# A change to a kernel

A Trainium2 kernel in Tile for eight cores. Each change is traced through the code before it is run; then its result is given, and at the end why.

## The inputs

From the reference program:

~~~python
D_MODEL = 1024
BATCH = 1
SEQ = 512
DEPTH = 2
N_A_LAYERS = DEPTH // 2
N_B_LAYERS = DEPTH - N_A_LAYERS
HEAD_DIM = 64
A_HEADS = D_MODEL // HEAD_DIM
A_WIDTH = A_HEADS * HEAD_DIM
B_WINDOWS = (128, 512, 2048)
B_DILATIONS = (1, 4, 16)
B_GROUPS = len(B_DILATIONS)
B_HEADS_PER_GROUP = D_MODEL // (2 * HEAD_DIM)
B_HEADS = B_GROUPS * B_HEADS_PER_GROUP
B_WIDTH = B_HEADS * HEAD_DIM
B_OUT_WIDTH = B_HEADS_PER_GROUP * HEAD_DIM
BLOCK = 128
NUM_BUCKETS = 32
MAX_DISTANCE = 2048
N_GROUPS = 4
EXPERTS_PER_GROUP = 4
N_EXPERTS = N_GROUPS * EXPERTS_PER_GROUP
TOP_K = 2
D_EXPERT = D_MODEL // 2
EPS = 1e-6
NEG = -1e30
SCALE = HEAD_DIM ** -0.5
kernel_name = "fox_dilated_yoco_hmoe"
_drawn_inputs = setup_float32
def setup_float32(seed: int = 0) -> dict:
    key = jax.random.key(0)
    ks = jax.random.split(key, 24)
    f32 = jnp.float32
    def nrm(k, shape, scale):
        return scale * jax.random.normal(k, shape, f32)
    def gain(k, shape):
        return 1.0 + 0.05 * jax.random.normal(k, shape, f32)
    res = (2 * DEPTH) ** -0.5
    return {
        "x": jax.random.normal(ks[0], (BATCH, SEQ, D_MODEL), f32),
        "a_norm": gain(ks[1], (N_A_LAYERS, D_MODEL)),
        "a_w_in": nrm(ks[2], (N_A_LAYERS, D_MODEL, 3 * A_WIDTH + A_HEADS), D_MODEL ** -0.5),
        "a_b_f": 2.0 + 0.5 * jax.random.normal(ks[3], (N_A_LAYERS, A_HEADS), f32),
        "a_q_gain": gain(ks[4], (N_A_LAYERS, HEAD_DIM)),
        "a_k_gain": gain(ks[5], (N_A_LAYERS, HEAD_DIM)),
        "a_w_out": nrm(ks[6], (N_A_LAYERS, A_WIDTH, D_MODEL), A_WIDTH ** -0.5 * res),
        "kv_norm": gain(ks[7], (D_MODEL,)),
        "kv_w": nrm(ks[8], (D_MODEL, 2 * B_WIDTH), D_MODEL ** -0.5),
        "kv_k_gain": gain(ks[9], (HEAD_DIM,)),
        "rel_bias": nrm(ks[10], (NUM_BUCKETS, B_HEADS), 0.5),
        "b_norm": gain(ks[11], (N_B_LAYERS, D_MODEL)),
        "b_w_q": nrm(ks[12], (N_B_LAYERS, D_MODEL, B_WIDTH), D_MODEL ** -0.5),
        "b_q_gain": gain(ks[13], (N_B_LAYERS, HEAD_DIM)),
        "b_w_out": nrm(ks[14], (N_B_LAYERS, B_OUT_WIDTH, D_MODEL), B_OUT_WIDTH ** -0.5 * res),
        "ffn_norm": gain(ks[15], (DEPTH, D_MODEL)),
        "moe_w_group": nrm(ks[16], (DEPTH, D_MODEL, N_GROUPS), D_MODEL ** -0.5),
        "moe_b_group": nrm(ks[17], (DEPTH, N_GROUPS), 0.01),
        "moe_w_expert": nrm(ks[18], (DEPTH, D_MODEL, N_EXPERTS), D_MODEL ** -0.5),
        "moe_b_expert": nrm(ks[19], (DEPTH, N_EXPERTS), 0.01),
        "moe_w_gate": nrm(ks[20], (DEPTH, N_EXPERTS, D_MODEL, D_EXPERT), D_MODEL ** -0.5),
        "moe_w_up": nrm(ks[21], (DEPTH, N_EXPERTS, D_MODEL, D_EXPERT), D_MODEL ** -0.5),
        "moe_w_down": nrm(ks[22], (DEPTH, N_EXPERTS, D_EXPERT, D_MODEL), D_EXPERT ** -0.5 * res),
    }
def setup_float32(seed=0):
    import zlib
    import numpy as np
    out = dict(_drawn_inputs(seed))
    spreads = {}
    factors = {'a_q_gain': 4.479,
     'a_k_gain': 3.84,
     'kv_norm': 6.537,
     'kv_k_gain': 8.0,
     'b_norm': 7.496,
     'b_q_gain': 8.0,
     'moe_b_group': 6.325,
     'moe_b_expert': 7.592}
    for name, (base, spread) in spreads.items():
        noise = np.random.default_rng([zlib.crc32(name.encode()), seed]).standard_normal(out[name].shape)
        drawn = base * np.exp(spread * noise) if base else spread * noise
        out[name] = __import__('jax').numpy.asarray(drawn.astype(out[name].dtype))
    for name, factor in factors.items():
        out[name] = (out[name] * factor).astype(out[name].dtype)
    return out
def setup_inputs():
    return {k: jnp.asarray(v).astype(jnp.bfloat16) for k, v in setup_float32(0).items()}
~~~

## The kernel

This version passes the check below. Parts that the changes do not touch are left out, as marked.

~~~python
import math
from contextlib import ExitStack
import numpy as np
import ml_dtypes
from concourse import mybir, bass
F32 = mybir.dt.float32
F16 = mybir.dt.float16
BF = mybir.dt.bfloat16
ACT = mybir.ActivationFunctionType
OP = mybir.AluOpType
AX = mybir.AxisListType
G8 = [list(range(8))]
S = 512
D = 1024
EPS = 1e-6
NEG = -1e30
CAP = 96
BROW = {"0q": (0, 384, 0, False), "0k": (384, 384, 0, True), "1q": (768, 256, 1, False),
        "1k": (1024, 256, 1, True), "2q": (1280, 256, 2, False), "2k": (1536, 256, 2, True)}
BL = 1792
PIECES = ((0, 128), (128, 256), (256, 384), (384, 512))
CHUNKS = [h * 4 + j for j in range(4) for h in range(2)]
def input_shard_spec():
    e8 = (None, ("core_a", "core_b", "hbm"), None, None)
    return {"moe_w_gate": e8, "moe_w_up": e8, "moe_w_down": e8}
def _bucket(dist):
    d = np.maximum(dist, 16).astype(np.float32)
    large = 16 + (np.log(d / np.float32(16)) / np.float32(math.log(2048 / 16)) * np.float32(16)).astype(np.int32)
    large = np.minimum(large, 31)
    return np.where(dist < 16, dist, large)
def _consts():
# ... lines 32 to 41 left out
    iota = np.tile(r[None, :].astype(np.float32), (128, 1))
    oh = np.zeros((33, BL), np.float32)
    def rows(o, n, g, delta):
        step = (1, 4, 4)[g]
        ok = (delta >= 0) & ((delta <= 128) if g < 2 else (delta % 4 == 0))
        bk = np.where(ok, _bucket(np.maximum(delta, 0) * step), 32)
        oh[bk, o + np.arange(n)] = 1.0
    for name, (o, n, g, up) in BROW.items():
        m = np.arange(n)
        rows(o, n, g, m - 127 if up else n - 129 - m if g == 0 else 127 - m)
    qr = np.tile(np.array([-64.0, -1.0, 0.0])[:, None], (1, 2 * S)).astype(np.float16)
    return dict(idb=idn.astype(bf), idh=idn.astype(np.float16), cb=cb, iota=iota.astype(np.float16), oh=oh.astype(bf),
                cf=np.concatenate([tri_in, pair, idn], axis=1), qr=qr)
def kernel(tc, ins, outs):
# ... lines 56 to 59 left out
    SYNC = mybir.DependencyInfo(mybir.DependencyClass.Sync, mybir.DependencyReason.DATA)
    NOSYNC = mybir.DependencyInfo(mybir.DependencyClass.NoSync, mybir.DependencyReason.DATA)
    def after(d, *ups):
        for u in ups:
            tc.add_manual_dep(d.ins, u.ins.name, SYNC, reason="pace")
        return d
    with ExitStack() as es:
        sb = es.enter_context(tc.sbuf_pool(name="sb", bufs=1))
        wk = es.enter_context(tc.sbuf_pool(name="wk", bufs=2))
        ps = es.enter_context(tc.psum_pool(name="ps", bufs=1))
        dr = es.enter_context(tc.tile_pool(name="dr", bufs=1, space=bass.MemoryType.DRAM))
        def mmt(shape, dt=F32, name="mm"):
            return ps.tile(shape, dt, tag="mm", bufs=5, name=name)
        def tpt(shape, dt, name="tp"):
            return ps.tile(shape, dt, tag="tp", bufs=2, name=name)
        def act_t(shape, dt=F32, name="ac"):
            return ps.tile(shape, dt, tag="ac", bufs=1, name=name)
        V, A, T, P_, SP = nc.vector, nc.scalar, nc.tensor, nc.gpsimd, nc.sync
        ET = mybir.EngineType
        inorder = {ET.PE, ET.Activation, ET.DVE}
        A.preload_act_table_set("natural_log_exp_and_others")
        xt = sb.tile([128, 4, D], BF, tag="p8", name="xt")
        nrm = sb.tile([28, 128], BF, name="nrm")
        idbt = sb.tile([128, 128], BF, name="idbt")
        identb = idbt[:]
        SP.dma_start(out=idbt[:], in_=cd["idb"][:, :])
        for t in range(4):
            (SP if t > 1 else A).dma_start(out=xt[:, t], in_=x_d[t * 128:(t + 1) * 128, :])
            if t == 0:
                A.dma_start(out=nrm[0:8, :], in_=ins["a_norm"][0].rearrange("(k p) -> k p", p=128))
        wa = sb.tile([128, 8, 386], BF, tag="w9", name="wa")
        win = ins["a_w_in"][0].rearrange("(k p) e -> p k e", p=128)
        cb = sb.tile([128, 640], BF, name="cb")
        cf = sb.tile([128, 384], F32, name="cf")
# ... lines 94 to 98 left out
        identt = sb.tile([128, 128], F16, name="identt")
        ident = identt[:]
        SP.dma_start(out=identt[:], in_=cd["idh"][:, :])
        def bcast(src, n, name):
            t = sb.tile([128, n], BF, name=name)
            P_.dma_start(out=t[:], in_=src.partition_broadcast(128))
            return t
        epsb = sb.tile([128, 1], F32, name="epsb")
        P_.memset(epsb[:], EPS)
        onesf = sb.tile([128, 128], F32, name="onesf")
        P_.memset(onesf[:], 1.0)
        bfb = bcast(ins["a_b_f"][0, bass.ds(pid * 2, 2)], 2, "bfb")
        ones64 = sb.tile([128, 64], F16, name="ones64")
        P_.memset(ones64[:], 1.0)
        cumx = sb.tile([128, 4, 2, 3], F16, name="cumx")
        P_.memset(cumx[:], 1.0)
        nmx = sb.tile([128, 4, 2, 3], F16, name="nmx")
# ... lines 116 to 123 left out
        qa = sb.tile([67, 2, S], F16, name="qa")
        ka = sb.tile([67, 2, S], F16, name="ka")
        SP.dma_start(out=qa[64:67].rearrange("p h s -> p (h s)"), in_=cd["qr"][:, :])
        iotat = sb.tile([128, 128], F16, name="iotat")
        iota = iotat[:]
        rel = sb.tile([33, 3], BF, name="rel")
        P_.memset(rel[32:33, :], NEG)
        P_.dma_start(out=rel[0:32, :].unsqueeze(2), in_=ins["rel_bias"].rearrange("b (g h) -> b g h", g=3)[:, :, bass.ds(pid, 1)])
        relb = sb.tile([33, 3, 128], BF, name="relb")
        P_.tensor_copy(relb[:], rel[:].unsqueeze(2).to_broadcast([33, 3, 128]))
        brow = sb.tile([128, BL], BF, tag="hA", name="brow")
        oh = sb.tile([33, BL], BF, tag="hB", name="oh")
        P_.dma_start(out=oh[:], in_=cd["oh"][:, :])
        xloc = sb.tile([128, 512], BF, name="xloc")
# ... lines 138 to 140 left out
        fng = [sb.tile([128, 512], BF, name=f"fng{l}") for l in range(2)]
        rbias = [sb.tile([64, 20], BF, name=f"rb{l}") for l in range(2)]
        wr = [sb.tile([128, 8, 20], BF, name=f"wr{l}") for l in range(2)]
        def load_route(l, *ups):
            for h in range(2):
                after(SP.dma_start(out=fng[l][h * 64:(h + 1) * 64, :], in_=ins["ffn_norm"][l, h * 512:(h + 1) * 512].partition_broadcast(64)), *ups)
            after(SP.dma_start(out=rbias[l][:, 0:4], in_=ins["moe_b_group"][l].partition_broadcast(64)), *ups)
            after(SP.dma_start(out=rbias[l][:, 4:20], in_=ins["moe_b_expert"][l].partition_broadcast(64)), *ups)
            after(SP.dma_start(out=wr[l][:, :, 0:4], in_=ins["moe_w_group"][l].rearrange("(k p) e -> p k e", p=128)), *ups)
            after(SP.dma_start(out=wr[l][:, :, 4:20], in_=ins["moe_w_expert"][l].rearrange("(k p) e -> p k e", p=128)), *ups)
        load_route(0)
        wao = sb.tile([128, 8, D], BF, tag="r16", name="wao")
        SP.dma_start(out=wao[:], in_=ins["a_w_out"][0].rearrange("(k p) e -> p k e", p=128))
        W = {}
        def load_w(l, nm, e, *ups, parts=1, which=None):
            src = ins["moe_w_" + nm]
            n = 4 if nm == "down" else 8
            if (l, nm, e) not in W:
                W[l, nm, e] = sb.tile([128, n, D if nm == "down" else 512], BF, tag=f"w_{nm}{e}", name=f"w_{nm}{l}{e}")
            m = n // parts
            for i in which or range(parts):
                after(SP.dma_start(out=W[l, nm, e][:, i * m:(i + 1) * m], in_=src[l, e].rearrange("(k p) f -> p k f", p=128)[:, i * m:(i + 1) * m]), *ups)
        load_w(0, "gate", 0)
        load_w(0, "up", 0)
        wkv = sb.tile([128, 8, 576], BF, tag="w9", name="wkv")
        bq_v = ins["b_w_q"][0].rearrange("(k p) e -> p k e", p=128)
        kv_v = ins["kv_w"][:].rearrange("(k p) e -> p k e", p=128)
        def load_kv(parts, *ups):
            for i in parts:
                g = i % 3
                o, src, off = ((g * 128, bq_v, 0), (g * 128 + 64, kv_v, 0), (384 + g * 64, kv_v, 1536))[i // 3]
                after(SP.dma_start(out=wkv[:, :, o:o + 64], in_=src[:, :, bass.ds(pid * 64 + g * 512 + off, 64)]), *ups)
        def lnexp_rsqrt(out, in_, scale, tmp):
            A.activation(tmp, in_, ACT.Ln, bias=epsb[0:in_.shape[0], :], scale=scale)
            A.activation(out, tmp, ACT.Exp, scale=-0.5)
        oT = sb.tile([128, 8, 64], F16, name="oT")
        ng = sb.tile([128, 28], F32, name="ng")
        xT = sb.tile([128, 8, S], F16, tag="x8", name="xT")
        ssx = sb.tile([128, 4], F32, name="ssx")
        rx = sb.tile([128, 4], F32, name="rx")
        ec = sb.tile([128, 4], F32, name="ec")
        dg = sb.tile([128, 4, 128], BF, name="dg")
        v = sb.tile([128, 4, 128], F16, name="v")
        lfp = sb.tile([128, 4, 2], F32, name="lfp")
        P_.memset(lfp[:], 0.0)
        gq = sb.tile([128, 2], F32, name="gq")
        def row_sq(pp, name):
            sq = wk.tile([128, S], BF, tag="sq", name=name + "sq")
            A.activation(sq[:], pp[:], ACT.Square)
            return sq
        def row_sum(sq, extra, name):
            ssp = tpt([128, S], F32, name + "ss")
            if extra is not None:
                T.matmul(ssp[:], onesb, extra, start=True, stop=False)
            T.matmul(ssp[:], blkb, sq[:], start=extra is None, stop=True)
            return ssp
        def row_rs(ssp, half, eps, name):
            cs = slice(half * 256, half * 256 + 256)
            rk = wk.tile([128, 256], F32, tag="rk", bufs=4, name=name + "rk")
            A.activation(rk[:], ssp[:, cs], ACT.Ln, bias=epsb[:] if eps else 0.0, scale=1.0 / 64)
            A.activation(rk[:], rk[:], ACT.Exp, scale=-0.5)
            return rk
        def rs_pair(ssp, name, between):
            rk = {}
            for half in (1, 0):
                cs = slice(half * 256, half * 256 + 256)
                rk[half] = wk.tile([128, 256], F32, tag="rk", bufs=4, name=name + "rk")
                A.activation(rk[half][:], ssp[:, cs], ACT.Ln, scale=1.0 / 64)
            between()
            for half in (1, 0):
                A.activation(rk[half][:], rk[half][:], ACT.Exp, scale=-0.5)
            return rk
        def halves():
            for half in range(2):
                yield half, slice(half * 256, half * 256 + 256)
        def dummy(n, rhs, lhs=None):
            pp = tpt([128, S], F32, "warm")
            ops = [T.matmul(pp[:], ident if lhs is None else lhs, rhs, start=True, stop=True) for i in range(n)]
            return ops[0]
        with tc.manual_schedule(engines=inorder):
            idle = sb.tile([128, 512], BF, tag="t_u", name="idle")
            V.memset(idle[:], 0.0)
            dummy(5, idle[:], idle[:, 0:128])
            ng_ps = act_t([128, 28], BF, "ng_ps")
            T.transpose(ng_ps[:, 0:8], nrm[0:8, :], identb[0:8, 0:8])
            V.tensor_copy(ng[:, 0:8], ng_ps[:, 0:8])
            xps = []
            for t in range(4):
                xps.append(mmt([128, 8, 128], BF, "xtp"))
                for k in range(8):
                    T.transpose(xps[t][:, k], xt[:, t, k * 128:(k + 1) * 128], identb)
            dummy(5, idle[:], idle[:, 0:128])
            def square_x(t):
                junk = wk.tile([128, D], BF, tag="junk", bufs=1, name="junk")
                A.activation(junk[:], xt[:, t], ACT.Square, accum_out=ssx[:, t:t + 1])
# ... lines 236 to 242 left out
            square_x(3)
            pk, pv, pq = (mmt([128, S], F32, n) for n in ("pk", "pv", "pq"))
            fp = act_t([128, 4, 2], F32, "fp")
            for k in range(8):
                T.matmul(pk[:], wa[:, k, 128:256], xT[:, k], start=(k == 0), stop=(k == 7))
# ... lines 248 to 254 left out
            zf = sb.tile([128, 4, 2], F32, name="zf")
# ... lines 256 to 258 left out
            za = sb.tile([128, 8], F32, name="za")
            V.scalar_tensor_tensor(za[:], zflat, -1.0, zflat, OP.mult, OP.min)
            ze = sb.tile([128, 8], F32, name="ze")
            A.activation(ze[:], za[:], ACT.Exp)
            A.activation(ze[:], ze[:], ACT.Ln, bias=1.0)
            lf = sb.tile([128, 4, 2], F32, name="lf")
# ... lines 265 to 270 left out
            ssk = row_sum(sqk, dgf, "k")
            ng_ps2 = tpt([128, 28], BF, "ng_ps2")
            T.transpose(ng_ps2[:], nrm[:], identb[0:28, 0:28])
            V.tensor_copy(ng[:, 8:28], ng_ps2[:, 8:28])
            V.scalar_tensor_tensor(gq[:, 0:1], ng[:, 24:25], 0.125, ng[:, 25:26], OP.mult, OP.mult)
            V.scalar_tensor_tensor(gq[:, 1:2], ng[:, 26:27], 0.125, ng[:, 27:28], OP.mult, OP.mult)
            for k in range(2, 8):
                T.matmul(pq[:], wa[:, k, 0:128], xT[:, k], start=False, stop=(k == 7))
            cp = act_t([128, 4, 2], F32, "cp")
            T.matmul(cp[:], tri_f, lf[:], start=True, stop=False)
            T.matmul(cp[:], onesf[:], lfp[:], start=False, stop=True)
            rk = rs_pair(ssk, "k", lambda: None)
            sqq = row_sq(pq, "q")
            def proj_v(ts):
                for t in ts:
                    for k in range(8):
                        T.matmul(pv[:, t * 128:(t + 1) * 128], xT[:, k, t * 128:(t + 1) * 128], wa[:, k, 256:384], start=(k == 0), stop=(k == 7))
# ... lines 288 to 295 left out
            rq = rs_pair(ssq, "q", lambda: None)
            kc = tpt([3, 2, S], F16, "kc")
            for h in range(2):
                for t in range(4):
                    T.transpose(kc[:, h, t * 128:(t + 1) * 128], cumx[:, t, h], ident)
            proj_v(range(1, 2))
            fillA = xT[:, 0]
# ... lines 303 to 307 left out
            qlo = wk.tile([128, 256], F32, tag="rk", bufs=4, name="qlo")
# ... lines 309 to 314 left out
            def s_sc(t):
                N = (t + 1) * 128
                ts = slice(t * 128, N)
                for h in range(2):
                    sc = scs[t, h] = mmt([128, N], F32, "sc")
                    T.matmul(sc[:], qa[0:66, h, ts], ka[0:66, h, 0:N], start=True, stop=False)
                    T.matmul(sc[:, ts], ident, maskb, start=False, stop=True)
            def s_max(t, h):
                V.tensor_reduce(nmx[:, t, h, 2:3], scs[t, h][:], AX.X, OP.max, negate=True)
            def s_row(t):
                nt = tpt([3, 2, 128], F16, "nt")
                for h in range(2):
                    T.transpose(nt[:, h], nmx[:, t, h], ident)
                V.tensor_copy(qa[64:67, :, t * 128:(t + 1) * 128], nt[:])
            def s_exp(t):
                ts = slice(t * 128, (t + 1) * 128)
                for h in range(2):
                    st = mmt([128, t + 1, 128], F32, "st")
                    for b in range(t + 1):
                        T.matmul(st[:, b], ka[:, h, b * 128:(b + 1) * 128], qa[:, h, ts], start=True, stop=(b < t))
                    T.matmul(st[:, t], ident, maskT, start=False, stop=True)
                    pT = wk.tile([128, 4, 128], F16, tag=f"pT{h}", name="pT")
                    A.activation(pT[:, 0:t + 1], st[:], ACT.Exp)
                    pTs[t, h] = pT
            def s_pv(t):
                po = (act_t if t % 2 else tpt)([128, 2, 128], F32, "po")
                for o in (1, 0):
                    for b in range(t + 1):
                        for h in range(2):
                            hp = slice(h * 64, (h + 1) * 64)
                            T.matmul(po[hp, o], ones64[:] if o else v[:, b, hp], pTs[t, h][:, b], start=(b == 0), stop=(b == t))
                rd = wk.tile([128, 128], F32, name="rd")
                A.activation(rd[:], po[:, 1], ACT.Ln)
                A.activation(rd[:], rd[:], ACT.Exp, scale=-1.0)
                return V.tensor_tensor(oT[:, 2 * t:2 * t + 2, :].rearrange("p a b -> p (a b)"), po[:, 0], rd[:], OP.mult)
# ... lines 350 to 382 left out
        def block(outs_, sems):
            return tc.collective(replica_groups=G8, shared_outs=outs_, sems=sems)
        def send(cc, i, out, in_, **kw):
            inc = cc.remote_dma_broadcast_einops(out, in_, remote_sem=cc.sems[i], **kw)
            cc.wait_inc(cc.sems[i], inc, acquire=[out])
        def route_tiles(l):
            xg = sb.tile([128, 8, 512], F16, tag="x8", name=f"xg{l}")
            Ga = sb.tile([128, 4, 20], F32, tag="t_Ga", name=f"Ga{l}")
            return xg, Ga
        bias = {}
        bscr = dr.tile([128, BL], BF, name="bscr")
        def bias_rows(*ups):
            after(SP.dma_start(out=bscr[:], in_=brow[:]), *ups)
        def bias_tables(*ups):
            bs = bscr[:]
            for nm, (o, n, g, up) in BROW.items():
                t = sb.tile([128, n - 128], BF, name="bias" + nm)
                after(SP.dma_start(out=t[:], in_=bass.AP(bs.tensor, bs.offset + o + 127, [[BL - 1, 128], [1, n - 128]])), *ups)
                bias[nm] = t
        def out_proj(lhs, w, terms):
            pps = [mmt([128, 256], F32, f"opj{i}") for i in range(2)]
            for half, cs in halves():
                for i, src in enumerate(terms):
# ... lines 406 to 414 left out
        def bias_sums():
            for g, (o, n) in enumerate(((0, 768), (768, 512), (1280, 512))):
                for i, c0 in enumerate(range(o, o + n, n // 2)):
                    pp = mmt([128, n // 2], F32, "bb")
                    T.matmul(pp[:], relb[:, g], oh[:, c0:c0 + n // 2], start=True, stop=True)
                    A.copy(brow[:, c0:c0 + n // 2], pp[:])
        def route(cc, l, pps, h, xg, Ga, fill):
            u = sb.tile([128, 512], F16, tag="t_u", name=f"u{l}")
            ss = wk.tile([128, 2], F32, name="ss")
            marks = {}
            tp = tpt([128, 4, 128], F16, "utp")
            uT = sb.tile([128, 4, 128], F16, tag="t_uT", name=f"uT{l}")
            for half, cs in halves():
                V.tensor_tensor(u[:, cs], pps[half][:], fng[l][:, cs], OP.mult)
                send(cc, half, xg[:, :, cs], u[:, cs], repeat="R (q p) c -> S (R p) q c", sizes={"q": 8})
                junk = wk.tile([128, D], BF, tag="junk", bufs=1, name="junk2")
                A.activation(junk[:, cs], pps[half][:], ACT.Square, accum_out=ss[:, half:half + 1])
                for k in (2 * half, 2 * half + 1):
                    T.transpose(tp[:, k], u[:, k * 128:(k + 1) * 128], ident)
                dummy(1 + half, fill)
            sp = act_t([128, 1], F32, "ssp")
            for half in range(2):
                T.matmul(sp[:], pair, ss[:, half:half + 1], start=(half == 0), stop=(half == 1))
            dummy(1, fill)
            marks["u"] = V.tensor_copy(uT[:], tp[:])
            rs = wk.tile([128, 1], F32, name="rs")
            lnexp_rsqrt(rs[:], sp[:], 1.0 / D, rs[:])
            lp = act_t([64, 20], F32, "lp")
            for k in range(8):
                T.matmul(lp[:], uT[:, k % 4, (k // 4) * 64:(k // 4 + 1) * 64], wr[l][:, k], start=(k == 0), stop=(k == 7))
            dummy(6 if l == 0 else 8, fill)
            if l == 0:
                bias_sums()
                dummy(1, fill)
            Gt = sb.tile([64, 20], F32, tag="t_Gt", name=f"Gt{l}")
            A.copy(Gt[:, 18:19], rs[0:64, :])
            A.copy(Gt[:, 19:20], rs[0:64, :])
            L = wk.tile([64, 20], F32, name="L")
            V.scalar_tensor_tensor(L[:], lp[:], rs[0:64, :], rbias[l][:], OP.mult, OP.add)
            ngm = wk.tile([64, 1], F32, name="ngm")
            V.tensor_reduce(ngm[:], L[:, 0:4], AX.X, OP.max, negate=True)
            Le = L[:, 4:20].rearrange("p (g e) -> p g e", g=4)
            gmx = wk.tile([64, 4], F32, name="gmx")
            V.tensor_reduce(gmx[:], Le, AX.X, OP.max)
            ee = wk.tile([64, 4, 4], F32, name="ee")
            V.tensor_tensor(ee[:], Le, gmx[:].unsqueeze(2).to_broadcast([64, 4, 4]), OP.subtract)
            A.activation(ee[:], ee[:], ACT.Exp)
            eg = wk.tile([64, 4], F32, name="eg")
            A.activation(eg[:], L[:, 0:4], ACT.Exp, bias=ngm[:], accum_out=Gt[:, 17:18])
            gm = wk.tile([64, 4], F32, name="gm")
            V.tensor_scalar(gm[:], L[:, 0:4], ngm[:], 0.0, OP.add, OP.is_lt)
            el = wk.tile([64, 4, 4], F32, name="el")
            V.scalar_tensor_tensor(el[:], gm[:].unsqueeze(2).to_broadcast([64, 4, 4]), NEG, L[:, 4:20].rearrange("p (g e) -> p g e", g=4), OP.mult, OP.add)
            m8 = wk.tile([64, 8], F32, name="m8")
# ... lines 469 to 472 left out
            for half, cs in halves():
                (V.tensor_copy if half else A.copy)(h[:, cs], pps[half][:])
            return marks
        h1 = sb.tile([128, 512], F32, name="h1")
        oR = sb.tile([128, 8, 64], F16, name="oR")
# ... lines 478 to 484 left out
        def moe(l, xg, Ga, marks, fill):
            mine = Ga[:, :, bass.ds(pid * 2, 2)]
            m = sb.tile([128, 4, 2], BF, tag="t_m", name=f"m{l}")
            marks["g"] = V.tensor_scalar(m[:], mine, 0.0, None, OP.is_gt)
            pos = act_t([128, 4, 2], F32, "pos")
            with tc.manual_schedule(engines={ET.PE}):
                for t in range(4):
                    for w in range(t + 1):
                        T.matmul(pos[:, t], trib if w == t else onesb, m[:, w], start=(w == 0), stop=(w == t))
                dummy(2, fill)
            pm = sb.tile([128, 4, 2], F32, tag="t_pm", name=f"pm{l}")
            V.tensor_scalar(pm[:], m[:], -1000.0, 1000.0, OP.mult, OP.add)
            V.tensor_tensor(pm[:], pm[:], pos[:], OP.add)
            def gather(pm, tag):
                P1 = sb.tile([128, 4, 2, CAP], F16, tag="t_P1", name=f"P1{l}")
                pps = [mmt([128, 2, 2 * CAP], F32, f"gat{i}") for i in range(4)]
                for t in range(4):
                    for e in range(2):
                        V.tensor_scalar(P1[:, t, e], iota[:, 0:CAP], pm[:, t, e:e + 1], Ga[:, t, 18:19], OP.is_equal, OP.mult)
                    for e0, e1 in ((0, 2),) if t else ((0, 1), (1, 2)):
                        for k in range(8):
                            hf, k4 = divmod(k, 4)
                            T.matmul(pps[k // 2][:, k % 2, e0 * CAP:e1 * CAP], xg[:, hf * 4 + t, k4 * 128:(k4 + 1) * 128], P1[:, t, e0:e1].rearrange("p e c -> p (e c)"), start=(t == 0 and e0 == 0 and k % 2 == 0), stop=(t == 3 and k % 2 == 1))
                xs = sb.tile([128, 8, 2 * CAP], F16, tag=tag, name=f"xs{l}")
                for i in range(4):
                    (V.tensor_copy if i % 2 else A.copy)(xs[:, 2 * i:2 * i + 2], pps[i][:])
                return xs
            g32 = sb.tile([128, 4, 2], F32, tag="t_g32", name=f"g32{l}")
            def experts(pm, xs):
                gi = sb.tile([128, 4], F32, tag="t_gi", name=f"gi{l}")
# ... lines 515 to 517 left out
                P = sb.tile([128, 4, 2, CAP], F16, tag="t_P", name=f"P{l}")
# ... lines 519 to 522 left out
                PT = sb.tile([CAP, 2, S], F16, tag="t_PT", name=f"PT{l}")
                for e in range(2):
                    cs = slice(e * CAP, (e + 1) * CAP)
                    pg, pu = mmt([128, 4, CAP], F32, "pg"), mmt([128, 4, CAP], F32, "pu")
                    for w, pp in ((W[l, "gate", e], pg), (W[l, "up", e], pu)):
                        for j in range(4):
                            for k in range(8):
                                marks["ffn"] = T.matmul(pp[:, j], w[:, k, j * 128:(j + 1) * 128], xs[:, k, cs], start=(k == 0), stop=(k == 7))
                    sg = wk.tile([128, 4, CAP], F32, tag="sg", name="sg")
                    marks["silu"] = A.activation(sg[:], pg[:], ACT.Silu)
                    hid = wk.tile([128, 4, CAP], BF, tag="hid", bufs=3, name="hid")
                    V.tensor_tensor(hid[:], sg[:], pu[:], OP.mult)
                    hids.append(hid)
                    tp = tpt([CAP, S], F16, "pttp")
                    for t in range(4):
                        T.transpose(tp[:, t * 128:(t + 1) * 128], P[:, t, e], ident)
                    (A.copy if e else V.tensor_copy)(PT[:, e], tp[:])
                return hids, PT
            def finisher(hids, PT, part, put):
                y = sb.tile([CAP, 2, 2, 512], BF, tag="t_y", name=f"y{l}")
                def down(pc, e):
                    c0, c1 = PIECES[pc]
                    pp = mmt([CAP, 2, c1 - c0], F32, "yp")
                    for j in range(4):
                        T.matmul(pp[:], hids[e][:, j], W[l, "down", e][:, j].rearrange("p (h c) -> p h c", h=2)[:, :, c0:c1], start=(j == 0), stop=(j == 3))
                    if e:
                        V.tensor_copy(y[:, e, :, c0:c1], pp[:])
                    else:
                        A.copy(y[:, e, :, c0:c1], pp[:])
                def combine(pc):
                    c0, c1 = PIECES[pc]
                    n = 512 // (c1 - c0)
                    for hf in range(2):
                        for tt in range(0, 4, n):
                            pp = mmt([128, n, c1 - c0], F32, "cmb")
                            for t in range(tt, tt + n):
                                for e in range(2):
                                    T.matmul(pp[:, t - tt], PT[:, e, t * 128:(t + 1) * 128], y[:, e, hf, c0:c1], start=(e == 0), stop=(e == 1))
                            put(tt + hf if n == 4 else tt, part[:, hf * 4 + tt:hf * 4 + tt + n, c0:c1], pp[:])
                return down, combine
            with tc.manual_schedule(engines={ET.PE}):
                xs = gather(pm, "t_xs")
            parts = experts(pm, xs)
            tc.add_manual_dep(A.preload_act_table_set("natural_log_exp_and_others").ins, marks["silu"].ins.name, NOSYNC, reason="order")
            part = sb.tile([128, 8, 512], BF, tag="p8", name=f"part{l}")
            rc = sb.tile([128, 8, 512], BF, tag="r8", name=f"rc{l}")
            rx_ = dr.tile([128, 8, 512], BF, name=f"rx{l}")
            ma = sb.tile([128, 4, 16], BF, tag="t_ma", name=f"ma{l}")
            V.tensor_scalar(ma[:], Ga[:, :, 0:16], 0.0, None, OP.is_gt)
            cnt = act_t([1, 16], F32, "cnt")
            for t in range(4):
                T.matmul(cnt[:], onesb[:, 0:1], ma[:, t], start=(t == 0), stop=(t == 3))
            nxi = sb.tile([1, 1], mybir.dt.int32, tag="t_nx", name=f"nx{l}")
            over = wk.tile([1, 16], F32, name="over")
            V.tensor_scalar(over[:], cnt[:], float(CAP), None, OP.subtract)
            V.tensor_reduce(nxi[:], over[:], AX.X, OP.max)
            def spread(cc, then=lambda: None):
                def put(tt, o, p):
                    marks["part"] = (V.tensor_copy if tt else A.copy)(o, p)
                down, combine = finisher(*parts, part, put)
                def leave(pc):
                    c0, c1 = PIECES[pc]
                    combine(pc)
                    send(cc, pc, rc[:, :, c0:c1], part[:, :, c0:c1], rearrange="R (S p) q c -> S (q p) R c")
# ... lines 587 to 599 left out
            def overflow(cc, again):
                nx = nc.values_load(nxi[0:1, 0:1], engines=[ET.PE, ET.Activation, ET.DVE, ET.SP, ET.Pool], min_val=-CAP, max_val=S - CAP,
                                    skip_runtime_bounds_check_because="a count of at most 512 tokens")
                with tc.If(nx > 0):
                    acc = sb.tile([128, 8, 512], BF, tag="p8", name=f"acc{l}")
                    gx = sb.tile([128, 4, 2], F32, tag="t_m2", name=f"gx{l}")
                    V.tensor_scalar(gx[:], pm[:], float(CAP), None, OP.is_ge)
                    V.tensor_tensor(gx[:], gx[:], g32[:], OP.mult)
                    with tc.For_i(0, 4) as t:
                        sc = sb.tile([128, 4], F32, tag="t_sc", name=f"sc{l}")
                        V.tensor_copy(sc[:, 0:2].unsqueeze(1), gx[:, bass.ds(t, 1), :])
                        V.tensor_copy(sc[:, 2:3].unsqueeze(1), Ga[:, bass.ds(t, 1), 18:19])
                        xq = sb.tile([128, 2, 512], F16, tag="t_xs", name=f"xq{l}")
# ... lines 613 to 615 left out
                        xqT = sb.tile([128, 8, 128], F16, tag="t_PT", name=f"xqT{l}")
                        xp = tpt([128, 8, 128], F16, "xqtp")
                        for k in range(8):
                            T.transpose(xp[:, k], xq[:, k // 4, (k % 4) * 128:(k % 4 + 1) * 128], ident)
                        V.tensor_copy(xqT[:], xp[:])
                        res = sb.tile([128, 2, 512], F32, tag="t_y", name=f"res{l}")
                        for e in range(2):
                            pg, pu = mmt([128, 512], F32, "pgx"), mmt([128, 512], F32, "pux")
                            for w, pp in ((W[l, "gate", e], pg), (W[l, "up", e], pu)):
                                for k in range(8):
                                    T.matmul(pp[:], xqT[:, k], w[:, k], start=(k == 0), stop=(k == 7))
                            sg = wk.tile([128, 512], F32, tag="sg", name="sgx")
                            marks["silu"] = A.activation(sg[:], pg[:], ACT.Silu)
                            hid = wk.tile([128, 512], BF, tag="hid", bufs=3, name="hidx")
                            V.tensor_tensor(hid[:], sg[:], pu[:], OP.mult)
                            hp = tpt([128, 4, 128], BF, "hidtp")
                            for j in range(4):
                                T.transpose(hp[:, j], hid[:, j * 128:(j + 1) * 128], identb)
                            hT = wk.tile([128, 4, 128], BF, tag="hid", bufs=3, name="hidT")
                            V.tensor_copy(hT[:], hp[:])
                            for hf in range(2):
                                pp = mmt([128, 512], F32, "ypx")
                                for j in range(4):
                                    T.matmul(pp[:], hT[:, j], W[l, "down", e][:, j, hf * 512:(hf + 1) * 512], start=(j == 0), stop=(j == 3))
                                if e == 0:
                                    V.tensor_scalar(res[:, hf], pp[:], sc[:, 0:1], None, OP.mult)
                                else:
                                    V.scalar_tensor_tensor(res[:, hf], pp[:], sc[:, 1:2], res[:, hf], OP.mult, OP.add)
                        for hf in range(2):
                            V.tensor_copy(acc[:, bass.ds(t + hf * 4, 1), :], res[:, hf:hf + 1])
                    send(cc, 4, rx_[:], acc[:], rearrange="R (S p) q c -> S (q p) R c")
                    el = sb.tile([128, 8, 512], BF, tag="p8", name=f"el{l}")
                    SP.dma_start(out=el[:], in_=rx_[:])
                    more = wk.tile([128, 512], F32, tag="sg", name="more")
                    V.tensor_tensor(more[:], el[:, 0], el[:, 1], OP.add)
                    for r in range(2, 8):
                        V.tensor_tensor(more[:], more[:], el[:, r], OP.add)
                    last = again(more)
                    if l == 0:
                        tc.add_manual_dep(A.preload_act_table_set("natural_log_exp_and_others").ins, last.ins.name, NOSYNC, reason="order")
            return rc, rx_, spread, overflow
        def total(rc, pc, h, hout):
            cs = slice(*PIECES[pc])
            pp = mmt([128, cs.stop - cs.start], F32, "rsm")
            for r in range(8):
                T.matmul(pp[:], identb, rc[:, r, cs], start=(r == 0), stop=(r == 7))
            return V.tensor_tensor(hout[:, cs], h[:, cs], pp[:], OP.add)
        wbo = sb.tile([64, 8, D], BF, tag="r16", name="wbo")
        load_w(0, "gate", 1, marks0["u"], parts=4, which=(2, 3))
        load_w(0, "up", 1, marks0["gt"])
        for e in range(2):
            load_w(0, "down", e, marks0["gt"])
        load_kv(range(4, 9), marks0["gt"])
        bias_rows(marks0["gt"])
        load_route(1, marks0["gt"])
        bias_tables()
        rc0, rx0, spread0, overflow0 = moe(0, xg0, Ga0, marks0, v[:].rearrange("p t c -> p (t c)"))
        hparts = [sb.tile([128, 512], BF, name=f"hpart{i}") for i in range(2)]
        def split_h1(eng, *ups):
            after(eng.tensor_copy(hparts[0][:], h1[:]), *ups)
            eng.tensor_tensor(hparts[1][:], h1[:], hparts[0][:], OP.subtract)
        split_h1(P_, marks0["g"])
        wkf = wkv[:].bitcast(F16)
        for i in range(9):
            o = ((i % 3) * 128, (i % 3) * 128 + 64, 384 + (i % 3) * 64)[i // 3]
            c = 8 if i // 3 else 16
            after(P_.tensor_tensor(wkf[:, :, o:o + 64], wkv[:, :, o:o + 64], ng[:, c:c + 8].unsqueeze(2).to_broadcast([128, 8, 64]), OP.mult), marks0["g"])
        qc = sb.tile([65, 3, S], F16, name="qc")
        kc2 = sb.tile([65, 3, S], F16, name="kc2")
        P_.memset(kc2[64:65], 1.0)
        v0 = sb.tile([128, 4, 128], F16, name="v0")
        v12 = sb.tile([128, 4, 2, 128], F16, name="v12")
        fill1 = v0[:].rearrange("p t c -> p (t c)")
        P_.memset(v0[:], 1.0)
        P_.memset(v12[:], 1.0)
        mT = sb.tile([64, 8, 64], F16, name="mT")
        nm0 = sb.tile([128, 4], F16, name="nm0")
        nm12 = sb.tile([128, 2, 4], F16, name="nm12")
        hsT = sb.tile([128, 4, 2, 64], F16, name="hsT")
        ssr = sb.tile([2, 64], BF, name="ssr")
        ssh = sb.tile([2, 64], BF, name="ssh")
        ssa = sb.tile([2, S], BF, name="ssa")
        low = sb.tile([2, 1], F32, name="low")
        P_.memset(low[:], -1.0)
        P_.memset(low[0:1], 0.0)
        xall = sb.tile([128, 8, 512], F16, tag="xb", name="xall")
        xall2 = dr.tile([128, 8, 512], F16, name="xall2")
        sqT = sb.tile([128, 8, 64], BF, name="sqT")
        def squares(k0, k1):
            A.activation(sqT[:, k0:k1], hsT[:].rearrange("p k h f -> p (k h) f")[:, k0:k1], ACT.Square)
        cmark = {}
        def perm(ap):
            return ap.rearrange("p (j r) -> p r j", r=4)
        pqks = {}
        def projC(g, ks):
            if g not in pqks:
                pqks[g] = mmt([128, S], F32, "pqk")
            for i in ks:
                k = CHUNKS[i]
                rhs = xall[:, i] if g == 0 else perm(xall[:, i])
                cmark[g] = T.matmul(pqks[g][:], wkf[:, k, g * 128:(g + 1) * 128], rhs, start=(i == 0), stop=(i == 7))
        with block([rc0[:], xall[:], ssa[:], rx0[:], xall2[:]], 11) as cc:
            hTs = []
            spread0(cc)
            for pc, (c0, c1) in enumerate(PIECES):
                js = slice(c0 // 128, c1 // 128)
                n = (c1 - c0) // 128
                hTs.append((tpt, tpt, act_t, mmt)[pc]([128, n, 128], F32, "hT"))
                for j in range(n):
                    for i, hp in enumerate(hparts):
                        T.matmul(hTs[pc][:, j], hp[:, c0 + j * 128:c0 + (j + 1) * 128], identb, start=(j == 0 and i == 0), stop=False)
                for j in range(n):
                    for r in range(8):
                        T.matmul(hTs[pc][:, j], rc0[:, r, c0 + j * 128:c0 + (j + 1) * 128], identb, start=False, stop=(r == 7 and j == n - 1))
                marks0["hs"] = (V.tensor_copy if pc else A.copy)(hsT[:, js], hTs[pc][:].rearrange("p k (h f) -> p k h f", h=2))
                send(cc, 5 + pc, xall[:, c0 // 64:c1 // 64], hsT[:, js].rearrange("p k h f -> p (k h) f"), repeat="R p k f -> S p k (R f)")
                squares(c0 // 64, c1 // 64)
            def again(more):
                V.tensor_tensor(h1[:], h1[:], more[:], OP.add)
                split_h1(V)
                tp = tpt([128, 4, 128], F32, "moreT")
                for k in range(4):
                    T.transpose(tp[:, k], more[:, k * 128:(k + 1) * 128], idf)
                V.tensor_tensor(hsT[:], hsT[:], tp[:].rearrange("p k (h f) -> p k h f", h=2), OP.add)
                squares(0, 8)
                send(cc, 10, xall2[:], hsT[:].rearrange("p k h f -> p (k h) f"), repeat="R p k f -> S p k (R f)")
                SP.dma_start(out=xall[:], in_=xall2[:])
                return marks0["silu"]
            pqks[0] = mmt([128, S], F32, "pqk")
            overflow0(cc, again)
            with tc.manual_schedule(engines=inorder):
                projC(0, range(2))
                sp = act_t([2, 64], F32, "sspr")
                for j in range(8):
                    T.matmul(sp[:], onesb[:, 0:2], sqT[:, j], start=(j == 0), stop=(j == 7))
                V.tensor_copy(ssh[:], sp[:])
                V.scalar_tensor_tensor(ssr[:], ssh[:], low[:], sp[:], OP.mult, OP.add)
                send(cc, 9, ssa[:], ssr[:], repeat="R p f -> S p (R f)")
                projC(0, range(2, 8))
        with tc.manual_schedule(engines=inorder):
            ecr = sb.tile([1, S], BF, name="ecr")
            V.tensor_scalar(ecr[:], ssa[0:1], 64 * EPS / D, 64 * EPS * EPS, OP.mult, OP.add)
            rsv = sb.tile([128, 8], F32, name="rsv")
            def rows_v():
                sv = act_t([128, 8], F32, "sv")
                for t in range(4):
                    T.matmul(sv[:, t:t + 1], ssa[:, t * 128:(t + 1) * 128], onesb[0:2, 0:1], start=True, stop=True)
                for r in range(4):
                    T.matmul(sv[:, 4 + r:5 + r], perm(ssa[:])[:, r], onesb[0:2, 0:1], start=True, stop=True)
                lnexp_rsqrt(rsv[:], sv[:], 1.0 / D, rsv[:])
            def sumC(sq, g):
                ssp = tpt([128, S], F32, "css")
                T.matmul(ssp[:], onesb[0:1, :], ecr[:] if g == 0 else perm(ecr[:]), start=True, stop=False)
                T.matmul(ssp[:], blkb, sq[:], start=False, stop=True)
                return ssp
            def normC(g, ssp):
                pp = pqks[g]
                rk = {half: row_rs(ssp, half, False, "c") for half in range(2)}
                for half, cs in halves():
                    V.scalar_tensor_tensor(qc[0:64, g, cs], pp[0:64, cs], gq[0:64, 1:2], rk[half][0:64, :], OP.mult, OP.mult)
                    V.tensor_tensor(kc2[0:64, g, cs], pp[64:128, cs], rk[half][64:128, :], OP.mult)
            def s12(g):
                sc = mmt([128, 4, 128], F32, "sc12")
                for r in range(4):
                    rs_ = slice(r * 128, (r + 1) * 128)
                    T.matmul(sc[:, r], qc[0:64, g, rs_], kc2[0:64, g, rs_], start=(r == 0), stop=False)
                T.matmul(sc[:], ident, bias[f"{g}q"][:].unsqueeze(1).to_broadcast([128, 4, 128]), start=False, stop=True)
                V.tensor_reduce(nm12[:, g - 1, :], sc[:], AX.X, OP.max, negate=True)
            def s0(ts):
                sc = mmt([128, 2, 256], F32, "sc0")
                for t in ts:
                    o = 0 if t else 128
                    T.matmul(sc[:, t % 2, o:256], qc[0:64, 0, t * 128:(t + 1) * 128], kc2[0:64, 0, max(t - 1, 0) * 128:(t + 1) * 128], start=(t % 2 == 0), stop=False)
                    T.matmul(sc[:, t % 2, o:256], ident, bias["0q"][:, o:256], start=False, stop=(t % 2 == 1))
                return sc
            def max0(ts, sc):
                if ts[0] == 0:
                    V.tensor_reduce(nm0[:, 0:1], sc[:, 0, 128:256], AX.X, OP.max, negate=True)
                    V.tensor_reduce(nm0[:, 1:2], sc[:, 1], AX.X, OP.max, negate=True)
                else:
                    V.tensor_reduce(nm0[:, 2:4], sc[:], AX.X, OP.max, negate=True)
            def proj_v0(ts):
                for t in ts:
                    for k in range(8):
                        T.matmul(pv0[:, t], xall[:, k, t * 128:(t + 1) * 128], wkf[:, CHUNKS[k], 384:448], start=(k == 0), stop=(k == 7))
            def evac_v12(rs_):
                for r in rs_:
                    A.activation(v12[:, r, :, 0:64], pv12[r // 2][:, r % 2].rearrange("p (g c) -> p g c", g=2), ACT.Copy, scale=rsv[:, 4 + r:5 + r])
            def proj_v12(rs_):
                for r in rs_:
                    for k in range(8):
                        T.matmul(pv12[r // 2][:, r % 2], perm(xall[:, k])[:, r], wkf[:, CHUNKS[k], 448:576], start=(k == 0), stop=(k == 7))
            sq = row_sq(pqks[0], "c0")
            projC(1, range(8))
            sq1 = row_sq(pqks[1], "c1")
            normC(0, sumC(sq, 0))
            projC(2, range(4))
            normC(1, sumC(sq1, 1))
            projC(2, range(4, 8))
            sq = row_sq(pqks[2], "c2")
            max0((0, 1), s0((0, 1)))
            ssp = sumC(sq, 2)
            pv12 = [mmt([128, 2, 128], F32, "pv12")]
            proj_v12((0,))
            sc23 = s0((2, 3))
# ... lines 821 to 823 left out
            proj_v12((1,))
            pv12.append(mmt([128, 2, 128], F32, "pv12"))
            rows_v()
            evac_v12(range(2))
            s12(2)
            nr0 = tpt([1, S], F16, "nr0")
            for t in range(4):
                T.transpose(nr0[:, t * 128:(t + 1) * 128], nm0[:, t:t + 1], ident)
            r0 = sb.tile([1, S], F16, name="r0")
            A.copy(r0[:], nr0[:])
            V.tensor_tensor(nm12[:, 0], nm12[:, 0], nm12[:, 1], OP.min)
            proj_v12(range(2, 4))
            evac_v12(range(2, 4))
            nr = tpt([1, S], F16, "nr")
            for r in range(4):
                T.transpose(nr[:, r * 128:(r + 1) * 128], nm12[:, 0, r:r + 1], ident)
            pv0 = mmt([128, 4, 64], F32, "pv0")
            proj_v0(range(4))
            V.tensor_tensor(qc[64:65, 1, :].rearrange("o (r j) -> o r j", r=4), nr[:].rearrange("o (r j) -> o r j", r=4), perm(r0[:]), OP.min)
            A.copy(qc[64:65, 2, :], qc[64:65, 1, :])
            V.tensor_copy(perm(qc[64:65, 0, :]), qc[64:65, 1, :].rearrange("o (r j) -> o r j", r=4))
            V.tensor_tensor(v0[:, :, 0:64], pv0[:], rsv[:, 0:4].unsqueeze(2).to_broadcast([128, 4, 64]), OP.mult)
            po = mmt([128, S], F32, "poc")
            ex = {}
            def exp12(g):
                st = mmt([128, 4, 128], F32, "st12")
                for r in range(4):
                    rs_ = slice(r * 128, (r + 1) * 128)
                    T.matmul(st[:, r], kc2[:, g, rs_], qc[:, g, rs_], start=(r == 0), stop=False)
                T.matmul(st[:], ident, bias[f"{g}k"][:].unsqueeze(1).to_broadcast([128, 4, 128]), start=False, stop=True)
                ex[g] = wk.tile([128, 4, 128], F16, tag="ex12", name="ex12")
                A.activation(ex[g][:], st[:], ACT.Exp)
            def exp0(b0):
                st = mmt([128, 2, 256], F32, "st0")
                for b in (b0, b0 + 1):
                    n = 256 if b < 3 else 128
                    T.matmul(st[:, b - b0, 0:n], kc2[:, 0, b * 128:(b + 1) * 128], qc[:, 0, b * 128:b * 128 + n], start=(b == b0), stop=False)
                    T.matmul(st[:, b - b0, 0:n], ident, bias["0k"][:, 0:n], start=False, stop=(b > b0))
                e = wk.tile([128, 512], F16, tag="ex0", name="ex0")
                n = 384 if b0 else 512
                A.activation(e[:, 0:n], st[:].rearrange("p b c -> p (b c)")[:, 0:n], ACT.Exp)
                ex[0, b0] = e
            def pv_12(g):
                for r in range(4):
                    T.matmul(perm(po[:])[:, r], v12[:, r, g - 1], ex[g][:, r], start=(g == 1 and r == 0), stop=False)
            def pv_0(b0):
                for b in (b0, b0 + 1):
                    n = 256 if b < 3 else 128
                    T.matmul(po[:, b * 128:b * 128 + n], v0[:, b], ex[0, b0][:, (b % 2) * 256:(b % 2) * 256 + n], start=False, stop=(b == 3))
            exp12(1)
# ... lines 874 to 880 left out
            rd = sb.tile([64, S], F32, name="rdc")
# ... lines 882 to 888 left out
        after(SP.dma_start(out=wbo[:], in_=ins["b_w_out"][0].rearrange("(k p) e -> p k e", p=64)), cmark[0])
        load_w(1, "gate", 1, cmark[0])
        load_w(1, "up", 1, cmark[0])
        mR = sb.tile([64, 8, 64], F16, name="mR")
        h3 = sb.tile([128, 512], F32, name="h3")
# ... lines 894 to 896 left out
        with block([xg1[:], Ga1[:]], 3) as cc:
            with tc.manual_schedule(engines={ET.PE}):
                _, pps = out_proj(mR, wbo, [rc0[:, r] for r in range(8)] + hparts)
                marks1 = route(cc, 1, pps, h3, xg1, Ga1, fill1)
        for e in range(2):
            load_w(1, "down", e, marks1["gt"])
        rc1, rx1, spread1, overflow1 = moe(1, xg1, Ga1, marks1, fill1)
        h4 = sb.tile([128, 512], BF, name="h4")
        fin = sb.tile([128, 8, 512], BF, name="fin")
        fin2 = dr.tile([128, 8, 512], BF, name="fin2")
        with block([rc1[:], fin[:], rx1[:], fin2[:]], 10) as cc:
            spread1(cc)
            def settle1(i, dst):
                for pc in range(len(PIECES)):
                    cs = slice(*PIECES[pc])
                    last = total(rc1, pc, h3, h4)
                    if dst is fin:
                        send(cc, i + pc, dst[:, :, cs], h4[:, cs], repeat="R p c -> S p R c")
                if dst is not fin:
                    send(cc, i, dst[:], h4[:], repeat="R p c -> S p R c")
                return last
            def again1(more):
                V.tensor_tensor(h3[:], h3[:], more[:], OP.add)
                last = settle1(9, fin2)
                SP.dma_start(out=fin[:], in_=fin2[:])
                return last
            settle1(5, fin)
            overflow1(cc, again1)
        for c0, c1 in ((0, 256), (256, 512)):
            for hf in range(2):
                (SP if hf else A).dma_start(out=outs[0][0].rearrange("(r p) c -> p r c", r=8)[:, :, hf * 512 + c0:hf * 512 + c1], in_=fin[hf * 64:(hf + 1) * 64, :, c0:c1])
~~~

## The check

Each version is built for the chip and then run in the instruction-level simulator with its race detector on. The run must end, and the outputs must be finite and agree with the reference within bounds. A version can fail by a data race, a semaphore race, a deadlock, NaN or inf, wrong values, a read of memory that it has not written, or a refusal by the build. The simulator fills memory that was never written with NaN and refuses most reads of bytes that still belong to an earlier tile. Tile gives a tile its slot at its first write; tiles of one tag take their slots in the order in which the code first writes them, while other ready work may be reordered; a deadlock over slots is found when the kernel is built.

## Change 1, to the kernel above

~~~diff
--- before.py
+++ after.py
@@ -742,6 +742,7 @@
                 SP.dma_start(out=xall[:], in_=xall2[:])
                 return marks0["silu"]
             pqks[0] = mmt([128, S], F32, "pqk")
+            T.matmul(pqks[0][:], ident, fill1, start=True, stop=True)
             overflow0(cc, again)
             with tc.manual_schedule(engines=inorder):
                 projC(0, range(2))
~~~

### Trace

1. The diff has one hunk with one added line. After `pqks[0] = mmt([128, S], F32, "pqk")` and before `overflow0(cc, again)`, TensorE gains `T.matmul(pqks[0][:], ident, fill1, start=True, stop=True)`. It touches PSUM tag "mm" (5 slots), the tile `pqks[0]`, and reads of `identt` and `v0`. No semaphore, send, shape or index is altered.

2. Operand legality. `ident` is `identt[:]`, [128, 128] F16. `fill1 = v0[:].rearrange("p t c -> p (t c)")` is [128, 4, 128] F16 seen as [128, 512]. The contraction covers 128 partitions, and the output is 128 partitions by S = 512 F32 columns, or 2048 bytes. The Trainium skill's PSUM page limits one matmul output to one 2 KiB bank, and this fills exactly one. Both operands are F16 in SBUF and the output is F32 in PSUM, so the form is legal.

3. Are the bytes of `v0` written before this read? `P_.memset(v0[:], 1.0)` covers the whole tile and stands above the `block(...)` that holds the new line. `v0` has its own default tag, so no other tile shares the bytes. `identt` is filled by `SP.dma_start(out=identt[:], in_=cd["idh"][:, :])` near the start. Tile tracks both read-after-write dependencies. The next printed writer of `v0` is `V.tensor_tensor(v0[:, :, 0:64], pv0[:], ...)`, which becomes a tracked write-after-read. This closes on the memset.

4. Does the added value leak into the projection? The product is identity times ones, so the bank holds 1.0 everywhere. Then `projC(0, range(2))` runs with `g in pqks` true and no new tile. At i = 0, `start=(i == 0)` is True over `pqks[0][:]`, all 512 columns. At i = 1 it accumulates; `projC(0, range(2, 8))` continues with i = 2..7, stop at 7. The start at i = 0 clears the written bits of the whole bank on all four quadrants and overwrites. The ones are lost before `row_sq(pqks[0], "c0")` reads. Both writers are matmuls on TensorE, and the skill's PSUM page states that their writes land in issue order; the tracked write-after-write keeps i = 0 behind the added line.

5. Slot timing is what really moves. Before, `pqks[0]` took its "mm" slot at projC's first matmul, after the conditional. Now it takes one before the `tc.If(nx > 0)` and holds it through. Can it get that slot? Among the earlier mm tiles in printed code are "yp", "cmb", and hTs[3] from `(tpt, tpt, act_t, mmt)[pc]`. The yp tiles are released by their copies into `y`, the cmb tiles by `put`, and hTs[3] by the copy into `hsT`. None of these needs `pqks[0]`. Part of `spread` is left out, and nothing is assumed about it.

6. Does the overflow body live with four slots? With trip t = 0, e = 0, `pgx` and `pux` take two; `pgx` goes after Silu, `pux` after the `hid` product. Then `ypx` for hf = 0 and 1 take one each, freed by the scaling into `res`. For e = 1 the same four follow, so eight tiles pass through four slots. Each consumer depends only on tiles already written and on `sc`, `hid` or `res`. Trip t = 3 repeats the pattern. Would two slots suffice? Yes, since the pair pg/pu is the largest set needed at once; four leave spare room. `again` uses "tp" for moreT, not "mm". No cycle follows.

7. Does a held PSUM tile across the conditional collide with anything? Five mm, two tp and one ac slots make 8 banks, so `pqks[0]` has a bank to itself while live. Nothing in the overflow names it. Its next accesses are projC's matmuls, again on TensorE.

8. Remote traffic. `xall` and `ssa` are untouched by the new line, and every `send` and its `wait_inc` remain. The added matmul needs no remote data, so a peer cannot wait on it in a new way, and it may run early once its slot is free.

9. Neighbours on TensorE. The line sits after the hT transposing sums and outside any `tc.manual_schedule`, so it may drift among ready work. It reads and writes nothing those sums use. An unread result is like `dummy`, whose bank is also never read.

10. Weighing. No fault was found. The riskiest new access is the write that leaves ones in the accumulator bank and pins a mm slot across the conditional. The value is closed by `start=(i == 0)` over the same full tile, and the slot by four remaining mm slots against a need of two. The forecast is a pass; a small doubt remains over builder handling of a PSUM tile kept live across the conditional and its loop.

Verdict before the run: it passes the check (chance of passing: 88 in 100).

### Result

The version deadlocked.

~~~text
concourse.bass_interp.DeadlockException: Deadlock detected!
Tile pgx_1328 (needed by I-1292, BassTileConditionalBlock from kernel.py::603) is waiting for a slot of tag 'mm' of pool 'ps' (bufs=5); only 1 of that tag's slots is held (by pqk_1283), but this control-flow block can't start until as many are free as its body uses.
If the tiles on a line above must be live at the same time, raise bufs= for their tag or give some of them another tag.
Core 0, ins I-1440, InstMatmult from kernel.py::716 deadlocked waiting for instruction I-1436, InstDMACopy from kernel.py::742 to complete in instruction I-1440
Core 0, ins I-1441, InstMatmult from kernel.py::716 deadlocked waiting for instruction I-1436, InstDMACopy from kernel.py::742 to complete in instruction I-1441
Core 0, ins I-1441, InstMatmult from kernel.py::716 deadlocked waiting for instruction I-1440, InstMatmult from kernel.py::716 to start in instruction I-1441
Core 0, ins I-1443, InstMatmult from kernel.py::751 deadlocked waiting for instruction I-1433, InstActivation from kernel.py::705 to complete in instruction I-1443
Core 0, ins I-1443, InstMatmult from kernel.py::751 deadlocked waiting for instruction I-1441, InstMatmult from kernel.py::716 to start in instruction I-1443
Core 0, ins I-1444, InstMatmult from kernel.py::751 deadlocked waiting for instruction I-1433, InstActivation from kernel.py::705 to complete in instruction I-1444
Core 0, ins I-1444, InstMatmult from kernel.py::751 deadlocked waiting for instruction I-1443, InstMatmult from kernel.py::751 to start in instruction I-1444
Core 0, ins I-1445, InstMatmult from kernel.py::751 deadlocked waiting for instruction I-1444, InstMatmult from kernel.py::751 to start in instruction I-1445
Core 0, ins I-1446, InstMatmult from kernel.py::751 deadlocked waiting for instruction I-1433, InstActiv
~~~

## Why change 1 failed

Another version passed the same check. Against the failing version:

~~~diff
--- before.py
+++ after.py
@@ -708,8 +708,8 @@
             return ap.rearrange("p (j r) -> p r j", r=4)
         pqks = {}
         def projC(g, ks):
-            if g not in pqks:
-                pqks[g] = mmt([128, S], F32, "pqk")
+            if 0 in ks:
+                pqks[g] = (mmt if g else act_t)([128, S], F32, "pqk")
             for i in ks:
                 k = CHUNKS[i]
                 rhs = xall[:, i] if g == 0 else perm(xall[:, i])
@@ -741,18 +741,16 @@
                 send(cc, 10, xall2[:], hsT[:].rearrange("p k h f -> p (k h) f"), repeat="R p k f -> S p k (R f)")
                 SP.dma_start(out=xall[:], in_=xall2[:])
                 return marks0["silu"]
-            pqks[0] = mmt([128, S], F32, "pqk")
-            T.matmul(pqks[0][:], ident, fill1, start=True, stop=True)
             overflow0(cc, again)
             with tc.manual_schedule(engines=inorder):
-                projC(0, range(2))
-                sp = act_t([2, 64], F32, "sspr")
+                projC(0, range(4))
+                sp = tpt([2, 64], F32, "sspr")
                 for j in range(8):
                     T.matmul(sp[:], onesb[:, 0:2], sqT[:, j], start=(j == 0), stop=(j == 7))
                 V.tensor_copy(ssh[:], sp[:])
                 V.scalar_tensor_tensor(ssr[:], ssh[:], low[:], sp[:], OP.mult, OP.add)
                 send(cc, 9, ssa[:], ssr[:], repeat="R p f -> S p (R f)")
-                projC(0, range(2, 8))
+                projC(0, range(4, 8))
         with tc.manual_schedule(engines=inorder):
             ecr = sb.tile([1, S], BF, name="ecr")
             V.tensor_scalar(ecr[:], ssa[0:1], 64 * EPS / D, 64 * EPS * EPS, OP.mult, OP.add)
~~~

The added `T.matmul(pqks[0][:], ident, fill1, start=True, stop=True)` is the first write of `pqks[0]`, so the tile takes its "mm" slot before `overflow0(cc, again)`. It keeps that slot until its last readers, in `normC(0, sumC(sq, 0))`, after `projC(0, ...)`.

The printed lines of the overflow body name eight "mm" tiles per trip: `pgx`, `pux` and two `ypx` for each of two experts. By the message's rule the conditional block can start only when as many slots are free as its body uses. One of `bufs=5` is held (pqk_1283) and four are free, and the build still waits, so the block counts as needing all five. The exact count is not printed.

The release stands behind the block: `projC` reads `xall`, and `SP.dma_start(out=xall[:], in_=xall2[:])` in `again` writes it inside the block. The message shows this as I-1440 waiting for I-1436. The block waits for the slot, and the slot waits for the block.

In the original passing kernel `pqks[0] = mmt(...)` stood in the same place. The first write came in `projC`, after the conditional, so no slot was held.

Hunk 2 deletes the added matmul and the early `mmt` call, so the first write again follows `overflow0`. This is a cure; hunk 1 also moves the tile from "mm" to `act_t`, which the original passing kernel did not need. The deciding rule comes from the message.

On a chip. The build stops while the instructions are being ordered, so no program exists and nothing reaches a chip.

The trace in hindsight. Step 6 went wrong: "Would two slots suffice? Yes, since the pair pg/pu is the largest set needed at once; four leave spare room." It took the peak of live tiles inside the conditional for what the block needs free before it can start. Tile schedules an `If` as a discrete unit, and the message says that its whole slot use must be free before it starts. Step 6's own count of eight tiles against four free slots was the warning.

Step 5 saw that the slot is taken before the `tc.If(nx > 0)` and held through it, but asked only whether `pqks[0]` can get it, not when it lets go. No step followed the release through `projC`'s `rhs = xall[:, i]` to the `xall` DMA in `again`, which puts it behind the block. The likeness to `dummy` in step 9 holds for the unread value but not for the slot: a `dummy` tile has no later use, while `pqks[0]` is used after the conditional.

Step 10 repeated the error with "four remaining mm slots against a need of two", and left the tile kept live across the conditional as only a small doubt. Steps 2 to 4 and the eight banks of step 7 hold.

To carry over. When a change moves a tile's first write ahead of a conditional block, check whether its release lies behind that block, and compare the slots left in its tag with the slots that the body uses, which can be all of the tag's `bufs` when it names that many tiles or more, not with its peak of live tiles.
